# A change to a kernel

A Trainium2 kernel in raw Bass. Each change is traced through the code before it is run; then its result is given, and at the end why.

## The inputs

From the reference program:

~~~python
D_MODEL = 1024
BATCH = 1
SEQ = 512
DEPTH = 1
POOL_WIDTH = D_MODEL // 2
POOL_WINDOWS = (2, 4, 8, 16)
N_POOL_GROUPS = len(POOL_WINDOWS)
POOL_GROUP = POOL_WIDTH // N_POOL_GROUPS
N_HEADS = 8
HEAD_DIM = 64
ATTN_WIDTH = N_HEADS * HEAD_DIM
MOBA_BLOCK = 256
MOBA_TOPK = 3
Q_CHUNK = 32
D_FF = 4 * D_MODEL
N_BRANCHES = 2
IN_WIDTH = POOL_WIDTH + 3 * ATTN_WIDTH + N_BRANCHES * D_MODEL
EPS = 1e-6
NEG = -1e30
CHUNK = 64
D_CONV = D_MODEL
CONV_WIDTH = 31
SSM_EXPAND = 2
D_INNER = SSM_EXPAND * D_MODEL
N_SSM_HEADS = D_INNER // HEAD_DIM
D_STATE = 128
N_GROUPS = 4
SSM_CONV_WIDTH = 4
D_XBC = D_INNER + 2 * N_GROUPS * D_STATE
D_FF_2 = ((8 * D_MODEL // 3 + 255) // 256) * 256
IN_COLS = 2 * D_CONV + D_INNER + D_XBC + N_SSM_HEADS + 2 * D_MODEL
NORM_EPS = 1e-6
LN_EPS = 1e-5
_drawn_inputs = setup_inputs
def setup_inputs(seed=0):
    out = dict(first_inputs(seed))
    for name, value in second_inputs(seed + 1).items():
        if name != "x":
            out[name + "_2"] = value
    return out
def setup_inputs(seed=0):
    import zlib
    import numpy as np
    out = dict(_drawn_inputs(seed))
    spreads = {}
    factors = {'norm_mix_pre': 2.92,
     'b_gate': 8.0,
     'pool_scale': 3.743,
     'norm_mix_post': 3.606,
     'norm_mlp_pre': 4.129,
     'norm_mlp_post': 12.375,
     'b_ada_mix_2': 8.0,
     'norm_mix_w_2': 3.515,
     'conv_dw_b_2': 42.42,
     'conv_ln_w_2': 24.13,
     'conv_ln_b_2': 200.0,
     'ssm_conv_b_2': 59.146,
     'd_skip_2': 200.0,
     'ssm_norm_w_2': 18.254,
     'b_ada_ffn_2': 24.077,
     'norm_ffn_w_2': 8.0}
    for name, (base, spread) in spreads.items():
        noise = np.random.default_rng([zlib.crc32(name.encode()), seed]).standard_normal(out[name].shape)
        drawn = base * np.exp(spread * noise) if base else spread * noise
        out[name] = __import__('jax').numpy.asarray(drawn.astype(out[name].dtype))
    for name, factor in factors.items():
        out[name] = (out[name] * factor).astype(out[name].dtype)
    return out
~~~

## The kernel

This version passes the check below. Parts that the changes do not touch are left out, as marked.

~~~python
from contextlib import ExitStack
import numpy as np
import concourse.bass as bass
from concourse import mybir
F32 = mybir.dt.float32
F32R = mybir.dt.float32r
ACT = mybir.ActivationFunctionType
ALU = mybir.AluOpType
AX = mybir.AxisListType
P = 128
S = 512
D = 1024
KC = D // P
# ... lines 14 to 16 left out
QT = S // P
# ... lines 18 to 20 left out
GH = 8
SSM_HEADS = GROUPS * GH
# ... lines 23 to 48 left out
T_DT = T_MLP + MLP_GROUPS * 16
# ... lines 50 to 62 left out
COLS = {}
# ... lines 64 to 73 left out
def build(nc, x_in, w_in, cols_in, poolw_in, ada_in, out):
# ... lines 75 to 79 left out
    with ExitStack() as ctx:
        def sb(name, shape, dt=F32):
            return ctx.enter_context(nc.sbuf_tensor(name, shape, dt))
        def sem(name):
            return ctx.enter_context(nc.semaphore(name))
        gemm_bank = [ctx.enter_context(nc.psum_tensor(f"gemm_bank{b}", [P, S], F32)) for b in range(4)]
        aux = [ctx.enter_context(nc.psum_tensor(f"aux_bank{b}", [P, S], F32)) for b in range(4)]
# ... lines 87 to 115 left out
        cb = scratch[:, 9, :]
# ... lines 117 to 122 left out
        y = arena[:, 0:8, :]
        pool_x = arena[:, 16:20, :]
        probs = arena[:, 20:24, :]
        probs_t = arena[:, 24:28, :]
        y_attn = arena[:, 20:28, :]
        q_s = arena[:, 28, :]
        k_s = arena[:, 29, :]
        v_s = arena[:, 30, :]
        v_n = arena[:, 31, :]
        win = [arena[:, 28, :], arena[:, 29, :]]
        relu = [arena[:, 16 + s, :] for s in range(2)]
        act_raw = [arena[:, 18 + s, :] for s in range(2)]
        tmp = sb("tmp", [P, 2, S])
        acc31 = sb("acc31", [P, 2, S])
        sq_acc = acc31[:, 0, :]
        seg1 = sb("seg1", [P, S])
        seg = [scratch[:, 15, :], seg1[:, :]]
        ln_sum = seg1[:, :]
        x_win = [seg[0], seg[1], state[:, 2, :]]
        dt_x, dt_e, dt_s, dt_q, dt_p = [scratch[0:SSM_HEADS, c, :] for c in range(5)]
        dt_row = scratch[0:SSM_HEADS, 5, :]
        cum = sb("cum", [SSM_HEADS, S])
        cum_t = sb("cum_t", [P, QT * SSM_HEADS])
        dt_t = sb("dt_t", [P, QT * SSM_HEADS])
        win_t = sb("win_t", [P, QT * SSM_HEADS])
        dec_t = sb("dec_t", [P, QT * SSM_HEADS])
        sel_g = sb("sel_g", [SSM_HEADS, GH], F32R)
        cum_lo = sb("cum_lo", [SSM_HEADS, S], F32R)
        cum_g, dt_g, win_g, dec_g = [sb(n, [P, QT, GH]) for n in ("cum_g", "dt_g", "win_g", "dec_g")]
        gcol = sb("gcol", [P, GCOLS])
        causal = sb("causal", [P, P])
        c_silu = sb("c_silu", [P, KC])
        mod = sb("mod", [P, 48])
        gain2 = sb("gain2", [P, 2 * KC])
        neg_exp_a = sb("neg_exp_a", [SSM_HEADS, 1])
        neg_mean = sb("neg_mean", [P, QT])
        group_inv = sb("group_inv", [P, GROUPS * QT])
        group_root = sb("group_root", [P, GROUPS * QT])
        sq = sb("sq", [P, 2, S])
        dist_at = nc.sbuf_base
        dist = sb("dist", [P, S])
        cum_hi = nc.alloc_sbuf_tensor_at("cum_hi", [SSM_HEADS, S], F32R, offset=dist_at)
        sq_sum = dist[:, :]
        y_sq = [sq[:, 0, :], sq[:, 1, :], tmp[:, 0, :], tmp[:, 1, :]]
        r_row = acc31[:, 1, :]
        cols = sb("cols", [P, NCOL])
        poolw = sb("poolw", [P, 4, P])
        u_sum = poolw[:, :, :].rearrange("p g n -> p (g n)")
        ident = sb("ident", [P, P])
        ones = sb("ones", [P, P])
        eps = sb("eps", [P, 2])
        table_out = sb("table_out", [P, 8])
        slopes = sb("slopes", [P, HEADS])
        recip_count = sb("recip_count", [P, 16])
        neg_max = sb("neg_max", [P, 2 * QT])
        row_sum = sb("row_sum", [P, 2 * QT])
# ... lines 179 to 203 left out
        b_hi_ready = sem("b_hi_ready")
        b_lo_ready = sem("b_lo_ready")
# ... lines 206 to 238 left out
        cum_step = sem("cum_step")
        cum_split = sem("cum_split")
        dtt_done = sem("dtt_done")
        dtt_ready = sem("dtt_ready")
        last_done = sem("last_done")
        last_ready = sem("last_ready")
        win_ready2 = sem("win_ready2")
        gcol_ready = sem("gcol_ready")
        u_ready = sem("u_ready")
        conv_init = sem("conv_init")
        tap = [sem(f"tap{q}") for q in range(2)]
        uc_ready = sem("uc_ready")
        c4_init = sem("c4_init")
        c4_step = sem("c4_step")
        silu_ready = sem("silu_ready")
        xcopy = sem("xcopy")
        xst_done = sem("xst_done")
        xdt_ready = sem("xdt_ready")
        bt_done = sem("bt_done")
        bn_ready = sem("bn_ready")
        cb_done = sem("cb_done")
        cbm_ready = sem("cbm_ready")
        xw_ready = sem("xw_ready")
        st_done = sem("st_done")
        st_step = sem("st_step")
        st_ready = sem("st_ready")
        row_done = sem("row_done")
        e_ready = sem("e_ready")
        seg_step = sem("seg_step")
        seg_ready = sem("seg_ready")
        segx_ready = sem("segx_ready")
        mt_ready = sem("mt_ready")
        ce_ready = sem("ce_ready")
        y_done = sem("y_done")
        yskip = sem("yskip")
        z_ready = sem("z_ready")
        yz_ready = sem("yz_ready")
        u_sum_step = sem("u_sum_step")
        ln_sum_step = sem("ln_sum_step")
        group_step = sem("group_step")
        mean_done = sem("mean_done")
        mean_ready = sem("mean_ready")
        mean_spread = sem("mean_spread")
        centered = sem("centered")
        ln_raw = sem("ln_raw")
        ln_silu = sem("ln_silu")
        groot_ready = sem("groot_ready")
        ginv_ready = sem("ginv_ready")
        gspread_done = sem("gspread_done")
        yop_raw = sem("yop_raw")
        gc_ready = sem("gc_ready")
        gs_ready = sem("gs_ready")
        ssm_step = sem("ssm_step")
        merged = sem("merged")
        f_raw = sem("f_raw")
        f_hi_ready = sem("f_hi_ready")
        f_lo_ready = sem("f_lo_ready")
        out_raw = sem("out_raw")
        ada_loaded = [ada_loaded0, ada_loaded1]
        block = ctx.enter_context(nc.Block())
        def col(name, k):
            c = COLS[name] + k
            return cols[:, c:c + 1] if isinstance(c, int) else cols[:, bass.ds(c, 1)]
# ... lines 302 to 305 left out
        def chunk(t, k):
            if isinstance(k, int):
                return t[:, k, :]
            return t[:, bass.ds(k, 1), :].rearrange("p a n -> p (a n)")
# ... lines 310 to 317 left out
        def _(sp):
# ... lines 319 to 324 left out
            with sp.Fori(1, P_END // 2) as i:
                for s in range(2):
                    sp.wait_ge(w_lo_ready, 2 * i + s - 1)
                    sp.dma_start(raw[s][:, :], w_in[bass.ds(2 * i + s, 1)].rearrange("a p n -> (a p) n")) \
# ... lines 329 to 337 left out
        def _(pool):
# ... lines 339 to 351 left out
            def low_parts(i, s):
                pool.wait_ge(w_loaded[s], 16 * i + 16)
                pool.wait_ge(w_hi_ready, 2 * i + s + 1)
                pool.tensor_tensor(wlo[s][:, :], raw[s][:, :], whi[s][:, :].bitcast(F32), ALU.subtract) \
# ... lines 356 to 367 left out
        def _(pe):
            def high_products(bank, slot, blocks, hi, lo, ready=None, of=slice(None)):
                for n, (blk, k) in list(enumerate(blocks))[of]:
                    if ready is not None:
                        pe.wait_ge(ready[0], ready[1] + n)
                    w = slice(blk * P, blk * P + P)
# ... lines 374 to 381 left out
            def tile_high(i, panel, t, p_it, t_it, blocks, hi, lo, ready=None, first=False, of=slice(None)):
# ... lines 383 to 393 left out
            def tile_pair(tiles, hi, lo, hi_ready, lo_ready, low_weights_first):
                for n in range(len(tiles[0][5])):
                    pe.wait_ge(hi_ready[0], hi_ready[1] + n)
                    for i, panel, t, p_it, t_it, blocks in tiles:
                        blk, k = blocks[n]
                        w = slice(blk * P, blk * P + P)
# ... lines 400 to 440 left out
            def pair_of_heads(i, first):
                def g(j):
                    tile(i, j // 2, j, 4, 8, wide(j), a_hi, a_lo, first=j % 2 == 0)
                def scores(head, qt):
# ... lines 445 to 450 left out
                    hp = slice(HEAD * head, HEAD * head + HEAD)
# ... lines 452 to 467 left out
                def values(head):
                    pe.wait_ge(t_read, 9 * i + 5 + 4 * head)
                    if head == 0:
                        pe.wait_ge(b_lo_ready, i + 1)
                    hp = slice(HEAD * head, HEAD * head + HEAD)
# ... lines 473 to 489 left out
                for head in range(2):
                    j = 5 + 2 * head
                    transposes(head, 0)
                    tile_high(i, j // 2, j, 4, 8, wide(j), a_hi, a_lo, of=slice(0, KC // 2))
                    transposes(head, 1)
                    high_products(j % 4, (j // 2) % 2, wide(j), a_hi, a_lo, of=slice(KC // 2, KC))
# ... lines 496 to 507 left out
            def branch_tiles(panel, t, k0):
                blocks = [[(4 * k + m, k0 + k) for k in range(4)] for m in range(4)]
                tile_pair([(0, P_BRANCH + panel, t + m, 0, 0, blocks[m]) for m in range(2)], b_hi, b_lo,
                          (b_hi_ready, k0 + 1), (b_lo_ready, k0 + 2), False)
# ... lines 512 to 528 left out
                for j in range(2, 4):
                    tile(i, P_WOUT + j // 2, T_WOUT + j, 2, 4, wide(j), a_hi, a_lo, first=j % 2 == 0)
            def sums_of_sum(steps, squares_made=None):
                pe.wait_ge(sq_sum_step, steps)
                parts = [sq_sum]
                if squares_made is not None:
                    pe.wait_ge(ysq_ready, squares_made)
                    parts.append(sq[:, 1, :])
                for n, of in enumerate(parts):
                    for j in range(QT):
                        mm = pe.matmul(aux[0][:, j:j + 1], of[:, j * P:(j + 1) * P], ones[:, 0:1],
                                       start=(n == 0 and j == 0), stop=(n == len(parts) - 1 and j == QT - 1),
                                       skip_group_check=True)
                mm.then_inc(sum_done, 1)
            sums_of_sum(9)
            spread(1)
            def mlp(i, first):
                tile_pair([(i, P_MLP, T_MLP + j, 8, 16, wide(j)) for j in range(2)], a_hi, a_lo,
                          (a_hi_ready, 2 * KC + 1), (a_lo_ready, 2 * KC + 1), True)
                if first:
                    sums(1)
                tile_high(i, P_MLP + 1, T_MLP + 2, 8, 16, wide(2), a_hi, a_lo, first=True)
                if first:
                    spread(2)
                tile_low(i, P_MLP + 1, T_MLP + 2, 8, wide(2), a_hi, first=True)
                for j in range(3, 8):
                    tile(i, P_MLP + j // 2, T_MLP + j, 8, 16, wide(j), a_hi, a_lo, first=j % 2 == 0)
                tile_pair([(i, P_MLP + 4, T_MLP + 8 + j, 8, 16, wide(j)) for j in range(2)], b_hi, b_lo,
                          (b_hi_ready, KC + KC * i + 1), (b_lo_ready, 1 + KC + KC * i + 1), False)
                for j in range(2, 8):
                    tile(i, P_MLP + 4 + j // 2, T_MLP + 8 + j, 8, 16, wide(j), b_hi, b_lo, first=j % 2 == 0)
                    if j == 3:
                        pe.wait_ge(ada_used, ADA_PIECES * i + ADA_PIECES)
                        for m in range(12):
                            mm = pe.matmul(aux[2][:, m:m + 1], ada_acc[:, m * P:(m + 1) * P], ones[:, 0:1],
                                           start=True, stop=True)
                        mm.then_inc(mod_done, 1)
            mlp(0, True)
            with pe.Fori(1, MLP_GROUPS) as i:
                mlp(i, False)
            sums_of_sum(17, 16)
            spread(3)
            sums(2)
            spread(4)
            tile_pair([(0, P_DT, T_DT, 0, 0, wide(0)), (0, P_GRP, T_GRP, 0, 0, wide(0))], a_hi, a_lo,
                      (a_hi_ready, 3 * KC + 1), (a_lo_ready, 3 * KC + 1), True)
            ident_h = ident[0:SSM_HEADS, 0:SSM_HEADS]
            def turn_sums():
                pe.wait_ge(cum_step, QT)
                for c in range(QT):
                    pe.transpose(aux[0][:, c * SSM_HEADS:(c + 1) * SSM_HEADS], cum[:, c * P:(c + 1) * P], ident_h)
                    mm = pe.transpose(aux[0][:, P + c * SSM_HEADS:P + (c + 1) * SSM_HEADS],
                                      dt_row[:, c * P:(c + 1) * P], ident_h)
                mm.then_inc(dtt_done, 1)
            def last_sums():
                pe.wait_ge(dtt_ready, 2)
                pe.matmul(aux[1][:, 0:P], ident[:, P - 1:P].to_broadcast([P, P]), cum_t[:, :], start=True, stop=True) \
                    .then_inc(last_done, 1)
            def ssm_group(i, first):
                def g(j):
                    tile(i, P_GRP + j // 2, T_GRP + j, 8, 16, [(2 * k + j % 2, k) for k in range(KC)], a_hi, a_lo,
                         first=j % 2 == 0)
                def third(n):
                    j, part = 13 + n // 3, n % 3
                    blocks = [(2 * k + j % 2, k) for k in range(KC)]
                    if part == 0:
                        tile_high(i, P_GRP + j // 2, T_GRP + j, 8, 16, blocks, a_hi, a_lo, first=j % 2 == 0,
                                  of=slice(0, KC // 2))
                    elif part == 1:
                        high_products((T_GRP + j) % 4, (P_GRP + j // 2) % 2, blocks, a_hi, a_lo, of=slice(KC // 2, KC))
                    else:
                        tile_low(i, P_GRP + j // 2, T_GRP + j, 8, blocks, a_hi, first=j % 2 == 0)
                def turn_x(k):
                    pe.wait_ge(silu_ready, 6 * i + k + 1)
                    if k >= 2:
                        pe.wait_ge(xdt_ready, 4 * i + k - 1)
                    for c in range(QT):
                        mm = pe.transpose(aux[k % 2][:, c * P:(c + 1) * P], e_row[k % 2][:, c * P:(c + 1) * P], ident[:, :])
                    mm.then_inc(xst_done, 1)
                def states(c):
                    pe.wait_ge(xw_ready, 3 * i + c + 1)
                    if c == 2:
                        pe.wait_ge(st_ready, 3 * i + 1)
                    pe.matmul(aux[2 + c % 2][:, :], b_n[:, c * P:(c + 1) * P], x_win[c],
                              start=True, stop=True).then_inc(st_done, 1)
                def row(hh):
                    if hh == 0:
                        pe.wait_ge(cum_split, 2)
                    if hh >= 2:
                        pe.wait_ge(seg_ready, 8 * i + hh - 1)
                    sel = sel_g[:, hh:hh + 1].to_broadcast([SSM_HEADS, P])
                    pe.matmul(aux[hh % 2][:, :], sel, cum_hi[:, :], start=True, stop=False)
                    pe.matmul(aux[hh % 2][:, :], sel, cum_lo[:, :], start=False, stop=True).then_inc(row_done, 1)
                def outputs(hh):
                    pe.wait_ge(mt_ready, 8 * i + hh + 1)
                    pe.wait_ge(ce_ready, 8 * i + hh + 1)
                    if hh == 4 or hh == 6:
                        pe.wait_ge(yskip, 4 * i + hh // 2 - 1)
                    hp = slice(HEAD * (hh % 2), HEAD * (hh % 2) + HEAD)
                    f = slice(HEAD * hh, HEAD * hh + HEAD)
                    for c in range(QT):
                        t_ = slice(c * P, (c + 1) * P)
                        mm = pe.matmul(aux[2 + hh // 2 % 2][hp, t_], x_dt[:, c, f], seg[hh % 2][:, t_],
                                       start=True, stop=(c == 0))
                        if c:
                            mm = pe.matmul(aux[2 + hh // 2 % 2][hp, t_], state[:, c - 1, f], e_row[hh % 2][:, t_],
                                           start=False, stop=True)
                    mm.then_inc(y_done, 1)
                if not first:
                    g(0)
                g(1), g(2), g(3)
                if first:
                    turn_sums(), last_sums()
                g(4), g(5), g(6)
                turn_x(0)
                g(7)
                turn_x(1)
                g(8)
# ... lines 647 to 663 left out
                pe.wait_ge(gcol_ready, 6 * i + 6)
# ... lines 665 to 674 left out
                for hh in range(GH):
                    outputs(hh)
                    if hh + 2 < GH:
# ... lines 678 to 683 left out
            def gate_tile(j, thirds=(0, 1, 2)):
                blocks = [(2 * k + j % 2, k) for k in range(KC)]
                if 0 in thirds:
                    tile_high(0, P_GATE + j // 2, T_GATE + j, 0, 0, blocks, a_hi, a_lo, first=j % 2 == 0,
                              of=slice(0, KC // 2))
                if 1 in thirds:
                    high_products((T_GATE + j) % 4, (P_GATE + j // 2) % 2, blocks, a_hi, a_lo, of=slice(KC // 2, KC))
# ... lines 691 to 721 left out
            for m in range(4):
                full(P_CONV + m, T_CONV + 2 * m, b_hi, b_lo,
                     *((b_hi_ready, B_USE_CONV + 1), (b_lo_ready, B_USE_CONV + 2), True) if m == 0 else ())
# ... lines 725 to 749 left out
            for m in range(4):
                full(P_SSM + m, T_SSM + 2 * m, b_hi, b_lo,
                     *((b_hi_ready, B_USE_SSM + 1), (b_lo_ready, B_USE_SSM + 2), False) if m == 0 else ())
# ... lines 753 to 755 left out
            for m in range(4):
                full(P_WOUT2 + m, T_WOUT2 + 2 * m, b_hi, b_lo,
                     *((b_hi_ready, B_USE_WOUT + 1), (b_lo_ready, B_USE_WOUT + 2), False) if m == 0 else ())
# ... lines 759 to 776 left out
        def _(act):
# ... lines 778 to 799 left out
            def roots(n, sem_, value, e=0):
                act.wait_ge(sem_, value)
                act.activation(root[:, :], aux[0][:, 0:QT], ACT.Sqrt, bias=eps[:, e:e + 1], scale=1.0 / D) \
                    .then_inc(root_ready, 1)
            def load_ada(piece, slot):
                act.dma_start(ada_w[slot], ada_in[bass.ds(piece, 1)].rearrange("a p n -> (a p) n")) \
# ... lines 806 to 814 left out
            with act.Fori(0, PAIRS) as i:
                def exps(head, qt):
# ... lines 817 to 819 left out
                    act.activation(probs[:, qt, 0:n], probs[:, qt, 0:n], ACT.Exp, bias=neg_max[:, u:u + 1],
# ... lines 821 to 841 left out
                act.activation(chunk(b_hi, i), aux[3][:, :], ACT.Copy).then_inc(b_hi_ready, 1)
            for b in range(4):
                act.wait_ge(bank_free[b], 1 + 2 * PAIRS)
            for m in range(KC):
                for k in (8 + m, m):
                    act.activation(gates[:, k, :], gates[:, k, :], ACT.Sigmoid, bias=col("b_gate", k)) \
# ... lines 848 to 852 left out
            for g4 in range(4):
                act.wait_ge(einsum_done, g4 + 1)
                act.activation(b_hi[:, 4 + g4, :], aux[g4][:, :], ACT.Identity, scale=col("pool_scale", g4)) \
                    .then_inc(b_hi_ready, 1)
# ... lines 857 to 876 left out
            def mlp(i, last):
                for j in range(8):
# ... lines 879 to 883 left out
                    act.activation(b_hi[:, j, :], relu[j % 2], ACT.Square).then_inc(b_hi_ready, 1)
# ... lines 885 to 903 left out
            def operand_shifted(n, shift):
                for k in range(KC):
                    act.wait_ge(pre_raw, KC * (n - 2) + k + 1)
                    act.activation(a_hi[:, k, :], a_raw[:, k, :], ACT.Identity, bias=mod[:, shift + k:shift + k + 1]) \
# ... lines 908 to 911 left out
            act.activation(dt_x, gemm_bank[T_DT % 4][0:SSM_HEADS, :], ACT.Identity,
                           bias=cols[0:SSM_HEADS, COLS["dt_bias"]:COLS["dt_bias"] + 1]).then_inc(bank_free[T_DT % 4], 1)
# ... lines 914 to 916 left out
            act.activation(dt_e, dt_e, ACT.Exp, scale=-1.0).then_inc(exp_dt_ready, 1)
            act.activation(neg_exp_a[:, :], cols[0:SSM_HEADS, COLS["a_log"]:COLS["a_log"] + 1], ACT.Exp) \
                .then_inc(exp_dt_ready, 1)
            round_weights(0, P_DT + 2, 0, T_DT + 1, 0)
            def window_exps():
                act.wait_ge(last_ready, 1)
                act.activation(dec_t[:, :], aux[1][:, 0:P], ACT.Exp).then_inc(win_ready2, 1)
                act.activation(win_t[:, :], win_t[:, :], ACT.Exp).then_inc(win_ready2, 1)
            def ssm_group(i, first):
# ... lines 926 to 932 left out
                def conv_start(q):
                    act.wait_ge(u_ready, 2 * i + q + 1)
                    act.activation(acc31[:, q, :], u_buf[:, q, :], ACT.Identity, bias=gc(G_CONV_B + q),
                                   scale=gc(G_CONV_W + CONV_TAPS * q + CONV_TAPS - 1)).then_inc(conv_init, 1)
                for q in range(2):
                    src = bank_of(2 * q + 1)
                    act.activation(u_buf[:, q, :], src, ACT.Sigmoid).then_inc(freed(2 * q + 1), 1)
                    grp_round(2 * q + 1)
                    if q == 0:
                        if not first:
                            act.wait_ge(gcol_ready, 6 * i + 6)
                            conv_start(0)
                    elif first:
                        window_exps()
                        act.wait_ge(gcol_ready, 6 * i + 6)
                        conv_start(0)
                conv_start(1)
                def c4_start(n):
                    j = 4 + n
                    src = bank_of(j)
                    if n >= 2:
                        act.wait_ge(silu_ready, 6 * i + n - 1)
                    act.activation(sq[:, n % 2, :], src, ACT.Identity, bias=gc(G_SSM_B + n),
# ... lines 956 to 963 left out
                        act.activation(e_row[n % 2], sq[:, n % 2, :], ACT.Silu).then_inc(silu_ready, 1)
                        act.wait_ge(silu_ready, 6 * i + n + 1)
                        act.activation(chunk(y_ssm, 4 * i + n), e_row[n % 2], ACT.Copy).then_inc(xcopy, 1)
                    else:
                        act.activation([b_t, c_t][n - 4], sq[:, n % 2, :], ACT.Silu).then_inc(silu_ready, 1)
                for n in range(6):
                    c4_start(n)
                    if n % 2 == 1:
                        grp_round(4 + n)
                    if n >= 1:
                        c4_end(n - 1)
                c4_end(5)
                src = bank_of(10)
                act.activation(chunk(g_conv, 2 * i), src, ACT.Copy).then_inc(freed(10), 1)
                act.wait_ge(bt_done, i + 1)
                act.activation(b_n, aux[0][:, :], ACT.Copy).then_inc(bn_ready, 1)
                src = bank_of(11)
                act.activation(chunk(g_conv, 2 * i + 1), src, ACT.Copy).then_inc(freed(11), 1)
                grp_round(11)
                def exp_row(hh):
                    act.wait_ge(row_done, 8 * i + hh + 1)
                    if hh >= 2:
                        act.wait_ge(y_done, 8 * i + hh - 1)
                    else:
                        act.wait_ge(xcopy, 4 * i + 4)
                    act.activation(e_row[hh % 2], aux[hh % 2][:, :], ACT.Exp).then_inc(e_ready, 1)
                def exp_seg(hh):
                    act.wait_ge(seg_ready, 8 * i + hh + 1)
                    act.activation(seg[hh % 2], seg[hh % 2], ACT.Exp).then_inc(segx_ready, 1)
                zbuf = [tmp[:, 0, :], tmp[:, 1, :], sq[:, 0, :], sq[:, 1, :]]
                z_after = (1, 4, 5, 7)
                def z_copy(q):
                    src = bank_of(12 + q)
                    act.activation(zbuf[q], src, ACT.Copy).then_inc(freed(12 + q), 1)
                    if q % 2 == 1:
                        grp_round(12 + q)
                for hh in range(GH):
                    exp_row(hh)
                    exp_seg(hh)
                    if hh in z_after:
                        z_copy(z_after.index(hh))
                for q in range(2):
                    act.wait_ge(tap[q], (CONV_TAPS - 1) * (i + 1))
                    act.activation(chunk(conv_u, 2 * i + q), acc31[:, q, :], ACT.Copy).then_inc(uc_ready, 1)
                for q in range(4):
                    act.wait_ge(freed(12 + q), free_value(T_GRP + 12 + q) + 4 * i)
                    act.activation(zbuf[q], zbuf[q], ACT.Silu).then_inc(z_ready, 1)
            ssm_group(0, True)
            with act.Fori(1, GROUPS) as i:
                ssm_group(i, False)
            def after(p, t):
                round_weights(0, p + 2, 0, t + 2, 0)
            load_table(ACT.Sqrt)
            act.wait_ge(yz_ready, 4 * GROUPS)
            for k in range(KC):
                act.wait_ge(centered, k + 1)
# ... lines 1020 to 1029 left out
            for k in range(KC):
                act.wait_ge(ln_raw, k + 1)
                value = b_raw[:, k, :]
                act.activation(value, value, ACT.Silu, bias=col("conv_ln_b", k)).then_inc(ln_silu, 1)
                act.wait_ge(ln_silu, k + 1)
                act.activation(b_hi[:, k, :], value, ACT.Copy).then_inc(b_hi_ready, 1)
# ... lines 1036 to 1058 left out
            act.activation(group_root[:, :], aux[0][:, 0:GROUPS * QT], ACT.Sqrt, bias=eps[:, 0:1],
                           scale=1.0 / (4 * P)).then_inc(groot_ready, 1)
            for m in range(2):
# ... lines 1062 to 1067 left out
                for k in range(4 * m, 4 * m + 4):
                    act.wait_ge(yop_raw, k + 1)
                    act.activation(b_hi[:, k, :], b_raw[:, k, :], ACT.Copy).then_inc(b_hi_ready, 1)
# ... lines 1071 to 1079 left out
            for m in range(4):
                for k in range(2 * m, 2 * m + 2):
                    act.wait_ge(merged, k + 1)
                    act.activation(b_hi[:, k, :], b_raw[:, k, :], ACT.Copy).then_inc(b_hi_ready, 1)
# ... lines 1084 to 1122 left out
        def _(dve):
# ... lines 1124 to 1128 left out
            def normed_shifted(n, q, base, part):
# ... lines 1130 to 1135 left out
                for k in range(KC):
                    dve.wait_ge(a_hi_ready, base + k + 1)
                    dve.scalar_tensor_tensor(a_lo[:, k, :], a_raw[:, k, :],
                                             mod[:, 24 * part + k:24 * part + k + 1], a_hi[:, k, :].bitcast(F32),
                                             ALU.add, ALU.subtract).then_inc(a_lo_ready, 1)
            def low_parts(use, gain, chunks=range(KC)):
                for k in chunks:
                    dve.wait_ge(a_hi_ready, use + k + 1)
                    dve.scalar_tensor_tensor(a_lo[:, k, :], h[:, k, :], col(gain, k), a_hi[:, k, :].bitcast(F32),
                                             ALU.mult, ALU.subtract).then_inc(a_lo_ready, 1)
# ... lines 1146 to 1166 left out
            dve.sem_inc(b_lo_ready, 1)
# ... lines 1168 to 1180 left out
            with dve.Fori(0, PAIRS) as i:
                def store(j, dst):
                    dve.wait_ge(tile_done, 8 * i + j + 1)
                    dve.tensor_tensor(dst, gemm_bank[j % 4][:, :], r_row, ALU.mult).then_inc(bank_free[j % 4], 1)
# ... lines 1185 to 1189 left out
                for head in range(2):
                    for qt in range(QT + 1):
                        if qt < QT:
# ... lines 1193 to 1197 left out
                            dve.scalar_tensor_tensor(probs[:, qt, 0:n], dist[:, S - n:S], slopes[:, bass.ds(2 * i + head, 1)],
# ... lines 1199 to 1217 left out
                dve.wait_ge(b_hi_ready, i + 1)
                dve.tensor_tensor(chunk(b_lo, i), aux[3][:, :], chunk(b_hi, i).bitcast(F32), ALU.subtract) \
                    .then_inc(b_lo_ready, 1)
            steps = 0
            dve.wait_ge(bank_free[3], 1 + 2 * PAIRS)
            for g in range(4):
                src = pool_x[:, g, :]
                if g:
                    dve.wait_ge(win_ready, g)
                for lvl in range(g + 1):
                    d = 1 << lvl
                    dst = win[lvl % 2]
                    dve.tensor_copy(dst[:, 0:d], src[:, 0:d]).then_inc(win_step, 1)
                    dve.tensor_tensor(dst[:, d:S], src[:, d:S], src[:, 0:S - d], ALU.add).then_inc(win_step, 1)
                    steps += 2
                    dve.wait_ge(win_step, steps)
                    src = dst
                w = 2 << g
                head_w = win[(g + 1) % 2]
                dve.tensor_tensor(head_w[:, 0:w - 1], src[:, 0:w - 1], recip_count[:, 0:w - 1], ALU.mult) \
# ... lines 1238 to 1240 left out
                dve.tensor_tensor(pool_x[:, g, 0:w - 1], head_w[:, 0:w - 1], pool_x[:, g, 0:w - 1], ALU.subtract) \
# ... lines 1242 to 1244 left out
                dve.scalar_tensor_tensor(pool_x[:, g, w - 1:S], src[:, w - 1:S], 1.0 / w, pool_x[:, g, w - 1:S],
                                         ALU.mult, ALU.subtract).then_inc(win_ready, 1)
            for g in range(4):
                dve.wait_ge(b_hi_ready, 4 + g + 1)
                dve.scalar_tensor_tensor(b_lo[:, 4 + g, :], aux[g][:, :], col("pool_scale", g),
                                         b_hi[:, 4 + g, :].bitcast(F32), ALU.mult, ALU.subtract).then_inc(b_lo_ready, 1)
            dve.wait_ge(gate_ready, 2 * KC)
            for m in range(KC):
# ... lines 1253 to 1261 left out
                for k in range(max(m - 1, 0), m if m < KC - 1 else KC):
                    dve.wait_ge(a_hi_ready, KC + k + 1)
                    dve.tensor_tensor(a_lo[:, k, :], a_raw[:, k, :], a_hi[:, k, :].bitcast(F32), ALU.subtract) \
# ... lines 1265 to 1276 left out
            def mlp(i, first, last):
                for j in range(8):
                    t = T_MLP + j
                    dve.wait_ge(tile_done, t + 16 * i + 1)
                    if j >= 2:
                        dve.wait_ge(b_hi_ready, 8 + 8 * i + j - 1)
# ... lines 1283 to 1288 left out
                    dve.wait_ge(b_hi_ready, 8 + 8 * i + j + 1)
                    dve.tensor_tensor(b_lo[:, j, :], act_raw[j % 2], b_hi[:, j, :].bitcast(F32), ALU.subtract) \
                        .then_inc(b_lo_ready, 1)
# ... lines 1292 to 1298 left out
                for j in range(8):
# ... lines 1300 to 1308 left out
                    if j == 5:
                        dve.wait_ge(mod_done, i + 1)
                        dve.tensor_tensor(mod[:, bass.ds(12 * i, 12)], aux[2][:, 0:12],
                                          cols[:, bass.ds(COLS["b_ada"] + 12 * i, 12)], ALU.add).then_inc(mod_ready, 1)
# ... lines 1313 to 1331 left out
            def step(ins):
                nonlocal n
                ins.then_inc(dt_step, 1)
# ... lines 1335 to 1354 left out
            dve.tensor_tensor(cum_lo[:, :], cum[:, :], cum_hi[:, :].bitcast(F32), ALU.subtract).then_inc(cum_split, 1)
            dve.wait_ge(dtt_done, 1)
            dve.tensor_copy(cum_t[:, :], aux[0][:, 0:P]).then_inc(dtt_ready, 1)
            dve.tensor_copy(dt_t[:, :], aux[0][:, P:2 * P]).then_inc(dtt_ready, 1)
            dve.wait_ge(dtt_ready, 2)
            dve.wait_ge(last_done, 1)
            dve.tensor_tensor(win_t[:, :], aux[1][:, 0:P], cum_t[:, :], ALU.subtract).then_inc(last_ready, 1)
            dve.wait_ge(win_ready2, 2)
            def ssm_group(i, first):
                def done(j):
                    dve.wait_ge(tile_done, T_GRP + 16 * i + j + 1)
                    return gemm_bank[(T_GRP + j) % 4][:, :]
                def freed(j):
                    return bank_free[(T_GRP + j) % 4]
                next_tap = [1, 1]
                def taps(count, chunks=(0, 1)):
                    for _ in range(count):
                        q = min(chunks, key=lambda c: next_tap[c])
                        d = next_tap[q]
                        next_tap[q] += 1
                        if d == 1:
                            dve.wait_ge(conv_init, 2 * i + q + 1)
                        else:
                            dve.wait_ge(tap[q], (CONV_TAPS - 1) * i + d - 1)
                        dve.scalar_tensor_tensor(acc31[:, q, d:S], u_buf[:, q, 0:S - d],
                                                 gc(G_CONV_W + CONV_TAPS * q + CONV_TAPS - 1 - d), acc31[:, q, d:S],
                                                 ALU.mult, ALU.add).then_inc(tap[q], 1)
                dve.tensor_copy(gcol[:, :], cols[:, bass.ds(COLS["group"] + GCOLS * i, GCOLS)]).then_inc(gcol_ready, 1)
                for dst, src in ((cum_g, cum_t), (dt_g, dt_t), (win_g, win_t), (dec_g, dec_t)):
                    dve.tensor_copy(dst[:, :, :], src[:, :].rearrange("p (c h) -> p c h", c=QT)[:, :, bass.ds(GH * i, GH)]) \
                        .then_inc(gcol_ready, 1)
                dve.tensor_copy(sel_g[:, :], ident[0:SSM_HEADS, bass.ds(GH * i, GH)]).then_inc(gcol_ready, 1)
                dve.wait_ge(gcol_ready, 6 * i + 6)
                for q in range(2):
                    src = done(2 * q + 1)
                    dve.wait_ge(freed(2 * q + 1), free_value(T_GRP + 2 * q + 1) + 4 * i)
                    src = done(2 * q)
                    dve.tensor_tensor(u_buf[:, q, :], u_buf[:, q, :], src, ALU.mult).then_inc(u_ready, 1)
                    dve.wait_ge(u_ready, 2 * i + q + 1)
                    dve.sem_inc(freed(2 * q), 1)
                    taps((11, 8)[q], (q,))
                def conv4(n):
                    j = 4 + n
                    acc = sq[:, n % 2, :]
                    bank = gemm_bank[(T_GRP + j) % 4][:, :]
                    dve.wait_ge(c4_init, 6 * i + n + 1)
                    for d in range(1, SSM_TAPS):
                        ins = dve.scalar_tensor_tensor(acc[:, d:S], bank[:, 0:S - d],
                                                       gc(G_SSM_W + SSM_TAPS * n + SSM_TAPS - 1 - d), acc[:, d:S],
                                                       ALU.mult, ALU.add)
                        if d < SSM_TAPS - 1:
                            ins.then_inc(c4_step, 1)
                            dve.wait_ge(c4_step, 12 * i + 2 * n + d)
                        else:
                            ins.then_inc(freed(j), 1)
                def x_times_dt(k):
                    dve.wait_ge(xst_done, 4 * i + k + 1)
                    heads = lambda ap: ap.rearrange("p c (h f) -> p c h f", h=2)
                    dve.tensor_tensor(heads(x_dt[:, :, k * P:(k + 1) * P]),
                                      heads(aux[k % 2][:, :].rearrange("p (c f) -> p c f", c=QT)),
                                      dt_g[:, :, 2 * k:2 * k + 2].unsqueeze(3).to_broadcast([P, QT, 2, HEAD]),
                                      ALU.mult).then_inc(xdt_ready, 1)
                def per_head(ap, vals):
                    return ap.rearrange("p (h f) -> p h f", h=GH), vals.unsqueeze(2).to_broadcast([P, GH, HEAD])
                def x_window(c):
                    a, b = per_head(x_dt[:, c, :], win_g[:, c, :])
                    dst = x_win[c]
                    if c == 0:
                        dve.wait_ge(xdt_ready, 4 * i + 4)
                    dve.tensor_tensor(dst.rearrange("p (h f) -> p h f", h=GH), a, b, ALU.mult).then_inc(xw_ready, 1)
                def next_state(c):
                    dve.wait_ge(st_done, 3 * i + c + 1)
                    bank = aux[2 + c % 2][:, :]
                    if c == 0:
                        dve.tensor_copy(state[:, 0, :], bank).then_inc(st_ready, 1)
                        return
                    dve.wait_ge(st_ready, 3 * i + c)
                    a, b = per_head(state[:, c - 1, :], dec_g[:, c, :])
                    dve.tensor_tensor(state[:, c, :].rearrange("p (h f) -> p h f", h=GH), a, b, ALU.mult) \
                        .then_inc(st_step, 1)
                    dve.wait_ge(st_step, 2 * i + c)
                    dve.tensor_tensor(state[:, c, :], state[:, c, :], bank, ALU.add).then_inc(st_ready, 1)
                def segments(hh):
                    dve.wait_ge(e_ready, 8 * i + hh + 1)
                    if hh >= 2:
                        dve.wait_ge(y_done, 8 * i + hh - 1)
                    if hh < 2:
                        dve.wait_ge(st_done, 3 * i + hh + 1)
                    for c in range(QT):
                        t_ = slice(c * P, (c + 1) * P)
                        ins = dve.tensor_scalar(seg[hh % 2][:, t_], aux[hh % 2][:, t_], cum_g[:, c, hh:hh + 1], 0.0,
                                                ALU.subtract, ALU.min)
                        if c < QT - 1:
                            ins.then_inc(seg_step, 1)
                        else:
                            ins.then_inc(seg_ready, 1)
                def weigh(hh):
                    dve.wait_ge(segx_ready, 8 * i + hh + 1)
                    dve.tensor_tensor(seg[hh % 2], seg[hh % 2], cb, ALU.mult).then_inc(mt_ready, 1)
                    dve.tensor_tensor(e_row[hh % 2], e_row[hh % 2], c_t, ALU.mult).then_inc(ce_ready, 1)
                def skip(k):
                    dve.wait_ge(y_done, 8 * i + 2 * k + 2)
                    dve.wait_ge(xcopy, 4 * i + k + 1)
                    yk = chunk(y_ssm, 4 * i + k)
                    dve.scalar_tensor_tensor(yk, yk, gc(G_D + k), aux[2 + k % 2][:, :], ALU.mult, ALU.add) \
                        .then_inc(yskip, 1)
                for n in range(6):
                    conv4(n)
                    taps(4)
                    if n >= 2:
                        x_times_dt(n - 2)
                for c in range(3):
                    x_window(c)
                taps(6)
                dve.wait_ge(cb_done, i + 1)
                dve.tensor_tensor(cb.rearrange("p (c l) -> p c l", c=QT), aux[1][:, :].rearrange("p (c l) -> p c l", c=QT),
                                  causal[:, :].unsqueeze(1).to_broadcast([P, QT, P]), ALU.mult).then_inc(cbm_ready, 1)
                dve.wait_ge(cbm_ready, i + 1)
                segments(0)
                next_state(0)
                next_state(1)
                weigh(0)
                segments(1)
                next_state(2)
                weigh(1)
                taps(4)
                for hh in range(2, GH):
                    segments(hh)
                    taps((2, 1, 1, 1, 1, 1)[hh - 2])
                    weigh(hh)
                    if hh % 2 == 1:
                        skip((hh - 3) // 2)
                assert next_tap == [CONV_TAPS, CONV_TAPS]
                for q in range(2):
                    dve.wait_ge(tap[q], (CONV_TAPS - 1) * (i + 1))
                if first:
                    dve.tensor_tensor(u_sum, acc31[:, 0, :], acc31[:, 1, :], ALU.add).then_inc(u_sum_step, 1)
                else:
                    for q in range(2):
                        dve.wait_ge(u_sum_step, 2 * i - 1 + q)
                        dve.tensor_tensor(u_sum, u_sum, acc31[:, q, :], ALU.add).then_inc(u_sum_step, 1)
                skip(3)
                for q in range(4):
                    dve.wait_ge(z_ready, 4 * i + q + 1)
                    dve.wait_ge(yskip, 4 * i + q + 1)
                    yk = chunk(y_ssm, 4 * i + q)
                    dve.tensor_tensor(yk, yk, [tmp[:, 0, :], tmp[:, 1, :], sq[:, 0, :], sq[:, 1, :]][q], ALU.mult) \
                        .then_inc(yz_ready, 1)
            ssm_group(0, True)
            with dve.Fori(1, GROUPS) as i:
                ssm_group(i, False)
            dve.wait_ge(mean_done, 1)
            dve.tensor_scalar(neg_mean[:, :], aux[0][:, 0:QT], -1.0 / D, None, ALU.mult).then_inc(mean_ready, 1)
            dve.wait_ge(mean_spread, 1)
            for k in range(KC + 2):
# ... lines 1510 to 1525 left out
            for k in range(KC):
                dve.wait_ge(b_hi_ready, B_USE_CONV + k + 1)
                dve.tensor_tensor(b_lo[:, k, :], b_raw[:, k, :], b_hi[:, k, :].bitcast(F32),
                                  ALU.subtract).then_inc(b_lo_ready, 1)
# ... lines 1530 to 1543 left out
            def y_operand(first, value, hi, hi_sem, hi_base, lo, lo_sem, spreads):
# ... lines 1545 to 1549 left out
                for k in range(KC):
                    dve.wait_ge(hi_sem, hi_base + k + 1)
                    dve.tensor_tensor(lo[:, k, :], value[:, k, :], hi[:, k, :].bitcast(F32),
                                      ALU.subtract).then_inc(lo_sem, 1)
            dve.wait_ge(ln_silu, KC)
            dve.wait_ge(tile_done, T_GATE2)
            y_operand(8, b_raw, b_hi, b_hi_ready, B_USE_SSM, b_lo, b_lo_ready, 2)
            dve.wait_ge(tile_done, T_SSM)
            dve.wait_ge(b_lo_ready, B_USE_SSM + 1 + KC)
            y_operand(0, a_raw, a_hi, a_hi_ready, A_USE_SSM, a_lo, a_lo_ready, 4)
            for k in range(KC + 1):
# ... lines 1561 to 1571 left out
                if k >= 1:
                    dve.wait_ge(b_hi_ready, B_USE_WOUT + k)
                    dve.tensor_tensor(b_lo[:, k - 1, :], b_raw[:, k - 1, :], b_hi[:, k - 1, :].bitcast(F32),
                                      ALU.subtract).then_inc(b_lo_ready, 1)
            def add_gated(k, t, part, n, done_count):
# ... lines 1577 to 1580 left out
                g_ = mod[:, c:c + 1] if isinstance(c, int) else mod[:, bass.ds(c, 1)]
# ... lines 1582 to 1593 left out
            dve.wait_ge(b_lo_ready, B_USE_WOUT + 1 + KC)
            dve.wait_ge(h_ready, 3 * KC)
            normed_shifted(6, 3, A_USE_FFN, 1)
            def ffn_up(grp, i, j, t_it, n_it):
# ... lines 1598 to 1609 left out
                dve.tensor_tensor(chunk(f_lo, kk), ffn_raw[s], chunk(f_hi, kk).bitcast(F32), ALU.subtract) \
# ... lines 1611 to 1709 left out
~~~

## The check

Each version is built for the chip and then run in the instruction-level simulator with its race detector on. The run must end, and the outputs must be finite and agree with the reference within bounds. A version can fail by a data race, a semaphore race, a deadlock, NaN or inf, wrong values, a read of memory that it has not written, or a refusal by the build. The simulator fills memory that was never written with NaN and refuses most reads of bytes that still belong to an earlier tile. The race detector takes semaphore waits and drains, with what follows from them, as order. Queue order serves between TensorE's matmuls and transposes, except in the row-tile case below; on another engine it does not order a compute instruction's write after an earlier compute instruction's read, whatever the distance. It also counts as data races, when nothing orders them, two engines on one PSUM bank and 32-partition quadrant, reads included; two matmuls from different row tiles of one tiling mode into one bank and quadrant; and two Pool instructions in which different Q7 cores both read or both write the same 16 partitions, the cores being counted from each operand's start partition. A wait on an engine's compute instruction covers its earlier compute instructions. Most reads of SBUF or PSUM bytes last written under another tensor's name are refused, padding included.

## Change 1, to the kernel above

~~~diff
--- before.py
+++ after.py
@@ -148,7 +148,7 @@
         dec_t = sb("dec_t", [P, QT * SSM_HEADS])
         sel_g = sb("sel_g", [SSM_HEADS, GH], F32R)
         cum_lo = sb("cum_lo", [SSM_HEADS, S], F32R)
-        cum_g, dt_g, win_g, dec_g = [sb(n, [P, QT, GH]) for n in ("cum_g", "dt_g", "win_g", "dec_g")]
+        neg_cum_g, dt_g, win_g, dec_g = [sb(n, [P, QT, GH]) for n in ("neg_cum_g", "dt_g", "win_g", "dec_g")]
         gcol = sb("gcol", [P, GCOLS])
         causal = sb("causal", [P, P])
         c_silu = sb("c_silu", [P, KC])
@@ -264,8 +264,6 @@
         st_ready = sem("st_ready")
         row_done = sem("row_done")
         e_ready = sem("e_ready")
-        seg_step = sem("seg_step")
-        seg_ready = sem("seg_ready")
         segx_ready = sem("segx_ready")
         mt_ready = sem("mt_ready")
         ce_ready = sem("ce_ready")
@@ -615,7 +613,7 @@
                     if hh == 0:
                         pe.wait_ge(cum_split, 2)
                     if hh >= 2:
-                        pe.wait_ge(seg_ready, 8 * i + hh - 1)
+                        pe.wait_ge(segx_ready, 8 * i + hh - 1)
                     sel = sel_g[:, hh:hh + 1].to_broadcast([SSM_HEADS, P])
                     pe.matmul(aux[hh % 2][:, :], sel, cum_hi[:, :], start=True, stop=False)
                     pe.matmul(aux[hh % 2][:, :], sel, cum_lo[:, :], start=False, stop=True).then_inc(row_done, 1)
@@ -988,8 +986,12 @@
                         act.wait_ge(xcopy, 4 * i + 4)
                     act.activation(e_row[hh % 2], aux[hh % 2][:, :], ACT.Exp).then_inc(e_ready, 1)
                 def exp_seg(hh):
-                    act.wait_ge(seg_ready, 8 * i + hh + 1)
-                    act.activation(seg[hh % 2], seg[hh % 2], ACT.Exp).then_inc(segx_ready, 1)
+                    if hh < 2:
+                        act.wait_ge(st_done, 3 * i + hh + 1)
+                    for c in range(QT):
+                        t_ = slice(c * P, (c + 1) * P)
+                        ins = act.activation(seg[hh % 2][:, t_], aux[hh % 2][:, t_], ACT.Exp, bias=neg_cum_g[:, c, hh:hh + 1])
+                    ins.then_inc(segx_ready, 1)
                 zbuf = [tmp[:, 0, :], tmp[:, 1, :], sq[:, 0, :], sq[:, 1, :]]
                 z_after = (1, 4, 5, 7)
                 def z_copy(q):
@@ -1380,7 +1382,10 @@
                                                  gc(G_CONV_W + CONV_TAPS * q + CONV_TAPS - 1 - d), acc31[:, q, d:S],
                                                  ALU.mult, ALU.add).then_inc(tap[q], 1)
                 dve.tensor_copy(gcol[:, :], cols[:, bass.ds(COLS["group"] + GCOLS * i, GCOLS)]).then_inc(gcol_ready, 1)
-                for dst, src in ((cum_g, cum_t), (dt_g, dt_t), (win_g, win_t), (dec_g, dec_t)):
+                dve.tensor_scalar(neg_cum_g[:, :, :],
+                                  cum_t[:, :].rearrange("p (c h) -> p c h", c=QT)[:, :, bass.ds(GH * i, GH)],
+                                  -1.0, None, ALU.mult).then_inc(gcol_ready, 1)
+                for dst, src in ((dt_g, dt_t), (win_g, win_t), (dec_g, dec_t)):
                     dve.tensor_copy(dst[:, :, :], src[:, :].rearrange("p (c h) -> p c h", c=QT)[:, :, bass.ds(GH * i, GH)]) \
                         .then_inc(gcol_ready, 1)
                 dve.tensor_copy(sel_g[:, :], ident[0:SSM_HEADS, bass.ds(GH * i, GH)]).then_inc(gcol_ready, 1)
@@ -1434,23 +1439,10 @@
                         .then_inc(st_step, 1)
                     dve.wait_ge(st_step, 2 * i + c)
                     dve.tensor_tensor(state[:, c, :], state[:, c, :], bank, ALU.add).then_inc(st_ready, 1)
-                def segments(hh):
-                    dve.wait_ge(e_ready, 8 * i + hh + 1)
-                    if hh >= 2:
-                        dve.wait_ge(y_done, 8 * i + hh - 1)
-                    if hh < 2:
-                        dve.wait_ge(st_done, 3 * i + hh + 1)
-                    for c in range(QT):
-                        t_ = slice(c * P, (c + 1) * P)
-                        ins = dve.tensor_scalar(seg[hh % 2][:, t_], aux[hh % 2][:, t_], cum_g[:, c, hh:hh + 1], 0.0,
-                                                ALU.subtract, ALU.min)
-                        if c < QT - 1:
-                            ins.then_inc(seg_step, 1)
-                        else:
-                            ins.then_inc(seg_ready, 1)
                 def weigh(hh):
                     dve.wait_ge(segx_ready, 8 * i + hh + 1)
-                    dve.tensor_tensor(seg[hh % 2], seg[hh % 2], cb, ALU.mult).then_inc(mt_ready, 1)
+                    dve.scalar_tensor_tensor(seg[hh % 2], seg[hh % 2], 1.0, cb, ALU.min, ALU.mult).then_inc(mt_ready, 1)
+                    dve.wait_ge(e_ready, 8 * i + hh + 1)
                     dve.tensor_tensor(e_row[hh % 2], e_row[hh % 2], c_t, ALU.mult).then_inc(ce_ready, 1)
                 def skip(k):
                     dve.wait_ge(y_done, 8 * i + 2 * k + 2)
@@ -1470,16 +1462,13 @@
                 dve.tensor_tensor(cb.rearrange("p (c l) -> p c l", c=QT), aux[1][:, :].rearrange("p (c l) -> p c l", c=QT),
                                   causal[:, :].unsqueeze(1).to_broadcast([P, QT, P]), ALU.mult).then_inc(cbm_ready, 1)
                 dve.wait_ge(cbm_ready, i + 1)
-                segments(0)
                 next_state(0)
                 next_state(1)
                 weigh(0)
-                segments(1)
                 next_state(2)
                 weigh(1)
                 taps(4)
                 for hh in range(2, GH):
-                    segments(hh)
                     taps((2, 1, 1, 1, 1, 1)[hh - 2])
                     weigh(hh)
                     if hh % 2 == 1:
~~~

### Trace

1. The diff, hunk by hunk.
 - `cum_g` becomes `neg_cum_g`, same shape [P, QT, GH].
 - `seg_step` and `seg_ready` are removed.
 - PE `row(hh)` waits on `segx_ready` instead of `seg_ready`, for banks `aux[0]` and `aux[1]`.
 - ACT `exp_seg` reads `aux[hh % 2]` in four 128-column pieces with bias `neg_cum_g`, writes `seg[hh % 2]`, and takes over the `st_done` wait.
 - DVE fills `neg_cum_g` with a multiply by -1.0.
 - DVE `segments` goes. `weigh` applies `min 1.0` after the exponential, and waits `e_ready` before the second product.
 - The three places that call `segments` are removed.

2. Is `neg_cum_g` written before its first read? DVE issues `gcol` (1), `neg_cum_g` (2), three copies (3 to 5) and `sel_g` (6). The count per group is still 6. ACT does `act.wait_ge(gcol_ready, 6 * i + 6)` before `conv_start(0)`, well ahead of `exp_seg`. At i=0 that is 6, and at i=3 it is 24. The bytes are written under the new name.

3. Can DVE rewrite `neg_cum_g` for group 1 while ACT still reads it for group 0? DVE passes `weigh(7)`, which waits `segx_ready >= 8`, before it reaches group 1. Only the last of the four activations increments, but a wait on it covers the three earlier ones. This reuse is ordered.

4. Are the new operands legal? The activation reads fp32 PSUM, takes a [P,1] SBUF fp32 bias and writes fp32 SBUF. ScalarE may read PSUM. The new `scalar_tensor_tensor` has two SBUF tensors starting at partition 0, with immediate 1.0, and reads no PSUM. The negating `tensor_scalar` has the form that `neg_mean` uses, from SBUF to SBUF. The output and input slices of each activation are both [128,128].

5. Does `row(hh)` now overwrite a bank still being read? For hh=2 in group 0, PE waits `segx_ready >= 1`. That increment follows both `exp_row(0)` and the four reads of `aux[0]` in `exp_seg(0)`. For hh=7 it waits 6, which is `exp_seg(5)` on `aux[1]`. In group 3, hh=2 waits 25. DVE no longer reads these banks in this phase, so ACT and DVE cannot collide through the removed reads. In the next group `turn_x(0)` waits `silu_ready >= 6 * i + 1`, an ACT instruction after all of the old group's bank reads. That also closes the group boundary.

6. Is `seg` free when ACT writes it? `seg[0]` and `seg[1]` are `x_win[0]` and `x_win[1]`. State matmuls read them, and ACT now waits `st_done >= 3i+1` and `3i+2`. At i=1 these are 4 and 5. For hh>=2, `exp_row(hh)` on the same queue has already waited `y_done >= 8i+hh-1`. At hh=2 that is 1, the completed PE read of `seg[0]`, and it also follows DVE's `mt_ready` write. At hh=7 it is 6, the reader of `seg[1]`. The removed DVE wait is thus replaced.

7. Does `weigh` still see `e_row` and `seg` complete? `segx_ready >= 8i+hh+1` precedes the first product, and `e_ready >= 8i+hh+1` precedes the second. PE waits both `mt_ready` and `ce_ready` in `outputs`. The next `x_window(0)` follows DVE's `skip(3)`, which waits `y_done >= 8i+8`, so its write to `seg[0]` is safe.

8. Could moving `next_state(0)` and `next_state(1)` ahead break banks or progress? They wait `st_done` 3i+1 and 3i+2 and read `aux[2]` and `aux[3]`. `states(2)` waits `st_ready >= 3i+1`, now supplied without first needing `e_ready`. ACT `exp_seg(0)` needs only the first state product. PE `row(2)` follows `outputs(0)`, whose `mt_ready` already implies `segx_ready >= 1`. No cycle appears. The PE lines around the first rows are left out, but their signals keep the same increments.

9. Does removing ACT's wait on DVE expose `z_copy`? `z_copy(0)` writes `tmp[:,0,:]`, last read by DVE in the previous group. ACT has since waited that DVE's later `gcol_ready`. `z_copy(2)` writes `sq[:,0,:]` after a `row_done` chain. Its PE work depends on the completed B/C phase, and ACT also waits `bt_done`. The printed evidence shows no order that came only from `seg_ready`.

10. What values enter the exponential now? Row entry t and per-partition entry s give `cum[t] - cum[s]` within a 128-step piece. `last_sums` taking row P-1 and the `dec_t` factor show that the sums belong to one piece. They decrease, so t >= s gives at most about 0, while t < s gives a positive value. At t=0, s=127 it is the whole piece's decay. Formerly `ALU.min` with 0.0 came before Exp, so every exponential stayed at most 1.

11. Can it exceed the fp32 Exp range, about 88? The total is the sum of 127 values of dt * exp(a_log). An average product above 88.7/127 = 0.70 is enough. The dt projection uses an operand whose norm weight is enlarged by 3.515, and 32 heads times four pieces offer many chances. The draws of `a_log` and `dt_bias` are not printed, so this is likely but not proven. For example, dt=0.7 with exp(a_log)=4 gives 356 and Exp returns inf. The Trainium skill's page "ScalarE: Activation LUTs" describes exp as overflowing far positive.

12. Does that inf reach an output? `min(inf, 1.0)` is 1.0, and `cb` is already masked to 0 for those entries, so the product is 0. On causal entries min with 1.0 matches exp(min(x,0)). Final numbers remain right. The infinity does stand in `seg` between ACT and DVE, however. The check's failures include NaN or inf, and `weigh` reads it.

13. Weighing: synchronisation, banks, counts and operands close. The riskiest new access is ACT's read of `aux[hh % 2]` in `exp_seg`, closed by `row` waiting `segx_ready`. The remaining fault is the unclamped exponential in the non-causal half, which likely yields inf on the way even though the clamp makes the output finite. If decay stays below 88, or only outputs are examined, the version passes. The forecast leans to an intermediate infinity, without certainty.

Verdict before the run: it produces NaN or inf (chance of passing: 50 in 100).

### Result

The version produced NaN or inf.

~~~text
NonfiniteError: dt.float32@aux_bank0_set:[[512, 128], [1, 128]]_acted has 6817 nonfinite elements, 41.607666015625%
~~~

## Trying a fix

Steps 10 to 12 found this: 6817 of 16384 elements (41.6%) in one piece's activation from `aux_bank0` overflow, fewer than its 8128 non-causal entries. The clamp must precede `Exp`; ScalarE can supply it as `exp(-relu(cum[s] - cum[t]))`, leaving `segments` off DVE.

~~~diff
--- before.py
+++ after.py
@@ -149,5 +149,5 @@
         sel_g = sb("sel_g", [SSM_HEADS, GH], F32R)
         cum_lo = sb("cum_lo", [SSM_HEADS, S], F32R)
-        neg_cum_g, dt_g, win_g, dec_g = [sb(n, [P, QT, GH]) for n in ("neg_cum_g", "dt_g", "win_g", "dec_g")]
+        cum_g, dt_g, win_g, dec_g = [sb(n, [P, QT, GH]) for n in ("cum_g", "dt_g", "win_g", "dec_g")]
         gcol = sb("gcol", [P, GCOLS])
         causal = sb("causal", [P, P])
@@ -265,4 +265,5 @@
         row_done = sem("row_done")
         e_ready = sem("e_ready")
+        seg_ready = sem("seg_ready")
         segx_ready = sem("segx_ready")
         mt_ready = sem("mt_ready")
@@ -991,6 +992,9 @@
                     for c in range(QT):
                         t_ = slice(c * P, (c + 1) * P)
-                        ins = act.activation(seg[hh % 2][:, t_], aux[hh % 2][:, t_], ACT.Exp, bias=neg_cum_g[:, c, hh:hh + 1])
-                    ins.then_inc(segx_ready, 1)
+                        ins = act.activation(seg[hh % 2][:, t_], aux[hh % 2][:, t_], ACT.Relu,
+                                             bias=cum_g[:, c, hh:hh + 1], scale=-1.0)
+                    ins.then_inc(seg_ready, 1)
+                    act.wait_ge(seg_ready, 8 * i + hh + 1)
+                    act.activation(seg[hh % 2], seg[hh % 2], ACT.Exp, scale=-1.0).then_inc(segx_ready, 1)
                 zbuf = [tmp[:, 0, :], tmp[:, 1, :], sq[:, 0, :], sq[:, 1, :]]
                 z_after = (1, 4, 5, 7)
@@ -1383,8 +1387,5 @@
                                                  ALU.mult, ALU.add).then_inc(tap[q], 1)
                 dve.tensor_copy(gcol[:, :], cols[:, bass.ds(COLS["group"] + GCOLS * i, GCOLS)]).then_inc(gcol_ready, 1)
-                dve.tensor_scalar(neg_cum_g[:, :, :],
-                                  cum_t[:, :].rearrange("p (c h) -> p c h", c=QT)[:, :, bass.ds(GH * i, GH)],
-                                  -1.0, None, ALU.mult).then_inc(gcol_ready, 1)
-                for dst, src in ((dt_g, dt_t), (win_g, win_t), (dec_g, dec_t)):
+                for dst, src in ((cum_g, cum_t), (dt_g, dt_t), (win_g, win_t), (dec_g, dec_t)):
                     dve.tensor_copy(dst[:, :, :], src[:, :].rearrange("p (c h) -> p c h", c=QT)[:, :, bass.ds(GH * i, GH)]) \
                         .then_inc(gcol_ready, 1)
~~~

`Relu` makes every exponent at most 0, so `Exp` cannot overflow. The wait on `seg_ready` covers all four pieces before the in-place `Exp`; `segx_ready` still frees the bank and releases `weigh`. `gcol_ready` still rises by 6 per group, and one of the two removed semaphores returns. The new risks are the `Relu` form and an ordering fault that the early stop hid, likely in left-out lines; both look small. Chance of passing: 88 in 100.

The patched version passed the check.

The run confirms that clamping before `Exp` cures the fault: `segments` stays off DVE, and the rows in `aux[hh % 2]` are still read by ACT alone. It was not run on a chip. The patch gives up the negated sums and adds a second ACT pass over `seg` for each head. `ALU.min` with 1.0 in `weigh` is left over; no run tested it removed. The `Relu` form and the ordering doubt passed together.

## Why change 1 failed

The rule comes from the check and the message: no activation's result may be inf, even one that a later `min` and a zero mask would remove. Before the change, `ALU.subtract, ALU.min` with 0.0 in `segments` kept each argument of this exponential at or below 0. By the code a chip would likely be unharmed (not run), since `min` turns inf into 1.0 and the finite, masked `cb` makes it 0.

The trace in hindsight. The forecast leaned the right way at even odds, and by the right cause. Steps 10 to 12 decided it and hold: the sign of cum[t] - cum[s], the threshold per step, and the inf that stands before `ALU.min`.

The failing run settles two doubts of steps 11 and 13: the decay does pass the fp32 range on these inputs, and intermediate values are examined. The check stopped at the activation's own result, before `weigh` read the inf.

Steps 8 and 9 rested partly on left-out PE lines. The failing run said nothing of them. The patched version keeps the moved `next_state` calls, the `z_copy` order and the `segx_ready` wait in `row`, and it passed; its ACT queue has one more wait, on `seg_ready`, which only ACT itself raises.

To carry over. When a clamp moves from before an Exp to after it, check the sign and size of the argument in the masked part too: a later `min` and a zero mask can save the final product, but the inf already exists where this check looks.
